# A change to a kernel

A Trainium2 kernel in raw Bass. Each change is traced through the code before it is run; then its result is given, and at the end why.

## The inputs

From the reference program:

~~~python
D_MODEL = 2048
BATCH = 1
SEQ = 512
DEPTH = 2
DEC_BATCH = 8
DEC_SEQ = 1
PAST_LEN = 4096
PAGE_SIZE = 128
HEAD_DIM = 128
H_HG = 4
H_ML = 6
H_RT = 6
W_HG = H_HG * HEAD_DIM
W_ML = H_ML * HEAD_DIM
W_RT = H_RT * HEAD_DIM
D_MIX = W_HG + W_ML + W_RT
CONV_W = 4
HG_CHUNK = 16
CHUNK = 64
ROPE_BASE = 10000.0
EPS = 1e-6
COL_SIZES = (W_HG, W_HG, W_HG,
             W_ML, W_ML, W_ML, H_ML, H_ML,
             W_RT, W_RT, W_RT,
             D_MIX)
N_IN = sum(COL_SIZES)
kernel_name = 'hymba_hgrn2_mlstm_retnet_step'
_drawn_inputs = setup_inputs
def setup_inputs(seed: int = 0) -> dict:
    key = jax.random.key(seed)
    ks = jax.random.split(key, 24)
    def nrm(k, shape, s):
        return s * jax.random.normal(k, shape, dtype=jnp.float32)
    return {
        'x_prompt': nrm(ks[0], (BATCH, SEQ, D_MODEL), 1.0),
        'x_sample': nrm(ks[1], (DEC_BATCH, DEC_SEQ, D_MODEL), 1.0),
        'state_hgrn': nrm(ks[2], (DEPTH, DEC_BATCH, H_HG, HEAD_DIM, HEAD_DIM), 0.5),
        'state_mlstm_C': nrm(ks[3], (DEPTH, DEC_BATCH, H_ML, HEAD_DIM, HEAD_DIM), 0.5),
        'state_mlstm_n': nrm(ks[4], (DEPTH, DEC_BATCH, H_ML, HEAD_DIM), 0.5),
        'state_mlstm_m': nrm(ks[5], (DEPTH, DEC_BATCH, H_ML), 1.0),
        'state_mlstm_conv': nrm(ks[6], (DEPTH, DEC_BATCH, CONV_W - 1, 2 * W_ML), 1.0),
        'state_ret': nrm(ks[7], (DEPTH, DEC_BATCH, H_RT, HEAD_DIM, HEAD_DIM), 0.5),
        'c_prompt': nrm(ks[8], (BATCH, D_MODEL), 1.0),
        'c_sample': nrm(ks[9], (DEC_BATCH, D_MODEL), 1.0),
        'g_norm': 1.0 + nrm(ks[10], (DEPTH, D_MODEL), 0.02),
        'w_ada': nrm(ks[11], (DEPTH, D_MODEL, 3 * D_MODEL), 0.5 * D_MODEL ** -0.5),
        'b_ada': nrm(ks[12], (DEPTH, 3 * D_MODEL), 0.02),
        'w_in': nrm(ks[13], (DEPTH, D_MODEL, N_IN), D_MODEL ** -0.5),
        'hgrn_lb': nrm(ks[14], (DEPTH, W_HG), 1.0),
        'mlstm_conv_w': nrm(ks[15], (DEPTH, CONV_W, 2 * W_ML), CONV_W ** -0.5),
        'mlstm_conv_b': nrm(ks[16], (DEPTH, 2 * W_ML), 0.02),
        'mlstm_b_i': nrm(ks[17], (DEPTH, H_ML), 0.1),
        'mlstm_b_f': jnp.linspace(3.0, 6.0, H_ML, dtype=jnp.float32)[None, :] + nrm(ks[18], (DEPTH, H_ML), 0.1),
        'mlstm_skip': 1.0 + nrm(ks[19], (DEPTH, W_ML), 0.02),
        'w_gn': 1.0 + nrm(ks[20], (DEPTH, D_MIX), 0.02),
        'w_out': nrm(ks[21], (DEPTH, D_MIX, D_MODEL), D_MIX ** -0.5),
        'g_final': 1.0 + nrm(ks[22], (D_MODEL,), 0.02),
    }
def setup_inputs(seed=0):
    import zlib
    import numpy as np
    out = dict(_drawn_inputs(seed))
    spreads = {}
    factors = {'mlstm_skip': 8.0, 'w_gn': 8.0, 'g_final': 2.826}
    for name, (base, spread) in spreads.items():
        noise = np.random.default_rng([zlib.crc32(name.encode()), seed]).standard_normal(out[name].shape)
        drawn = base * np.exp(spread * noise) if base else spread * noise
        out[name] = __import__('jax').numpy.asarray(drawn.astype(out[name].dtype))
    for name, factor in factors.items():
        out[name] = (out[name] * factor).astype(out[name].dtype)
    return out
~~~

## The kernel

This version passes the check below. Parts that the changes do not touch are left out, as marked.

~~~python
from contextlib import ExitStack
import numpy as np
import concourse.bass as bass
from concourse import mybir
F32 = mybir.dt.float32
F32R = mybir.dt.float32r
U8 = mybir.dt.uint8
ALU = mybir.AluOpType
ACT = mybir.ActivationFunctionType
P = 128
DEPTH, D, T, NS, HD = 2, 2048, 512, 8, 128
KB = D // P
TOK = T + NS
HALF = TOK // 2
# ... lines 15 to 26 left out
PAD = CONV_W - 1
# ... lines 28 to 30 left out
LEVELS = 7
ADA_N = 512
ADA_GROUPS = 2 * D // ADA_N
ADA_K = 2
ADA_PIECES = KB // ADA_K
ADA_SLOTS = 5
# ... lines 37 to 43 stand in the diff
LOW_FIRST = 4
TILES = 4 * NH + KB
R_GN, R_SKIP, R_CW = 0, NH, NH + H_ML
# ... lines 47 to 53 left out
C_ONE = C_SUM + 9
# ... lines 55 to 69 left out
def constants():
# ... lines 71 to 75 left out
    lm = np.zeros((128, LEVELS * 128), f)
    for v in range(LEVELS):
# ... lines 78 to 102 left out
def program(nc, x_prompt, x_sample, st_hg, st_c, st_n, st_m, st_conv, st_rt, c_prompt, c_sample, g_norm,
# ... lines 104 to 106 left out
    with ExitStack() as ctx:
        def sb(name, *shape, dt=F32):
            return ctx.enter_context(nc.sbuf_tensor(name, list(shape), dt))
        def sem(name):
            return ctx.enter_context(nc.semaphore(name))
        pj = ctx.enter_context(nc.psum_tensor("pj", [P, 4, 512], F32))
        mx = ctx.enter_context(nc.psum_tensor("mx", [P, 4, 512], F32))
        cst = sb("cst", P, N_CST)
        lmask = sb("lmask", P, LEVELS * 128, dt=U8)
        with nc.sbuf_tensor("rows", [P, 2 * KB * TOK], F32) as rows_t:
            pass
        hh = sb("hh", P, KB, TOK, dt=F32R)
# ... lines 119 to 126 stand in the diff
        x0, x1 = xv[:, 0:PAD + TOK], xv[:, PAD + TOK:2 * (PAD + TOK)]
        v, q, k = (xv[:, 2 * PAD + m * TOK:2 * PAD + (m + 1) * TOK] for m in (2, 3, 4))
        t1, t2, t3, t4 = (sb(n, P, TOK) for n in ("t1", "t2", "t3", "t4"))
        with nc.sbuf_tensor("whi_third", [P, LEVELS * T], F32R) as third_t:
            pass
        whi_third = third_t[:, T * 2 + 384:T * 2 + 384 + KB * P]
        lev = sb("lev", P, LEVELS, T)
        qd, dt = sb("qd", P, T), sb("dt", P, T)
        z, zw = sb("z", P, TOK), sb("zw", P, TOK)
        a = t1[:, 0:T].rearrange("p (c t) -> p c t", c=NC)
        kt = t2[:, 0:T].rearrange("p (c t) -> p c t", c=NC)
# ... lines 138 to 140 left out
        with nc.sbuf_tensor("wlo_third", [P, KB * P], F32R) as wlo_third:
            pass
# ... lines 143 to 147 left out
        levf = lev[:].rearrange("p a b -> p (a b)")
        q_pairs = levf[:, 0:2 * HD]
        rope_t = levf[:, 2 * HD:2 * HD + 2 * TOK]
        iw = levf[:, 2 * HD + 2 * TOK:2 * HD + 2 * TOK + T]
        with nc.sbuf_tensor("spare_piece", [P, D], F32) as spare_t:
            pass
# ... lines 154 to 167 left out
        gate_a = levf[:, LEVELS * T - 512:LEVELS * T]
# ... lines 169 to 189 left out
        def y_tile(n):
            return (x0, x1)[n][:, 0:TOK] if n < 2 else (t1, t2, t3, t4)[n % 4][:]
        ident = cst[:, C_ID:C_ID + 128]
        ones = cst[:, C_ONE:C_ONE + 128]
        pair = cst[0:GR, C_PAIR:C_PAIR + 2]
        ssum = cst[:, C_SUM:C_SUM + 9]
# ... lines 196 to 202 stand in the diff
        gate_used, gate_added, gate_tr, gate_ready = sem("gate_used"), sem("gate_added"), sem("gate_tr"), sem("gate_ready")
        ada_used = sem("ada_used")
        adb_in = [sem(f"adb_in{j}") for j in range(ADA_SLOTS)]
        raw_in = [sem(f"raw_in{j}") for j in range(2)]
        hi_done, lo_done = sem("hi_done"), sem("lo_done")
# ... lines 208 to 213 left out
        xt_ready, xt_taken = sem("xt_ready"), sem("xt_taken")
        silu_log, silu_sig, silu_exp = sem("silu_log"), sem("silu_sig"), sem("silu_exp")
        sct_made, sct_ready, sct_taken = sem("sct_made"), sem("sct_ready"), sem("sct_taken")
        init_done, lb_diff, lb_ln = sem("init_done"), sem("lb_diff"), sem("lb_ln")
        lb_log, lb_exp = sem("lb_log"), sem("lb_exp")
        prm_tr, prm_taken = sem("prm_tr"), sem("prm_taken")
# ... lines 220 to 225 stand in the diff
        head_done = sem("head_done")
        ps = {n: sem("p_" + n) for n in ("score", "tr", "u", "o", "back", "cback",
# ... lines 228 to 237 left out
        fin_act, fin_dve = sem("fin_act"), sem("fin_dve")
        half_done = sem("half_done")
# ... lines 240 to 250 stand in the diff
        FIN_BANKS = (mx[:, 0], mx[:, 1], pj[:, 0], pj[:, 1], mx[:, 2], pj[:, 2], pj[:, 3])
        def fin_place(i):
            return i % 5 if i < FIN_EARLY else (i - FIN_EARLY + 5) % 7
# ... lines 254 to 262 left out
        def scorec(l, h, x):
            per = [LEVELS + 1 if k == "hg" else 1 for k in KINDS]
            return l * sum(per) + sum(per[:h]) + x
        def fold(m):
            if m == 0:
                return t3[:, 0:T]
            if m == LEVELS:
# ... lines 270 to 273 left out
        def ada_slot(piece):
            s = piece % ADA_SLOTS
            first = 2 * ADA_N * s if s < 3 else (2 * (PAD + TOK) if s == 3 else 0)
            at = (levf if s < 3 else xv)[:, first:first + 2 * ADA_N]
            return at.rearrange("p (k n) -> p k n", k=ADA_K)
        def ada_quarter(piece_pair):
# ... lines 280 to 292 stand in the diff
            return 3 * (h - FIRST_ML) + x
        def head_of(l, h):
            kind = KINDS[h]
            i = KINDS[:h].count(kind)
# ... lines 297 to 311 left out
        def _(e):
            def load(t, par, src):
                e.wait_ge(lo_done, t - 1)
                for b in range(2):
                    e.dma_start(raw[:, 2 * par + b, :].rearrange("p (k n) -> p k n", k=KB // 2),
                                src[:, b * KB // 2:(b + 1) * KB // 2, :]).then_inc(raw_in[par], 16)
            def params(l):
                for r0, r1, src in (
                        (R_GN, R_SKIP, w_gn[l].rearrange("(r d) -> r d", d=HD)),
                        (R_SKIP, R_CW, skip[l].rearrange("(r d) -> r d", d=HD)),
                        (R_CW, R_CB, conv_w[l].rearrange("j (r d) -> (j r) d", d=HD)),
                        (R_CB, R_NORM, conv_b[l].rearrange("(r d) -> r d", d=HD)),
                        (R_NORM, R_LB, g_norm[l].rearrange("(r d) -> r d", d=HD)),
                        (R_LB, N_PRM, hgrn_lb.rearrange("l (r d) -> (l r) d", d=HD))):
                    e.dma_start(prow[r0:r1, :], src).then_inc(prm_in, 16)
                e.dma_start(brow[0:3 * KB, :], b_ada[l].rearrange("(r d) -> r d", d=HD)).then_inc(prm_in, 16)
                e.dma_start(brow[3 * KB:N_BIAS, :], g_final.rearrange("(r d) -> r d", d=HD)).then_inc(prm_in, 16)
            def first_tiles(l, tiles=(0, 1)):
                for j in tiles:
                    col = COLS[KINDS[0]][j]
                    for b in range(2):
                        e.dma_start(raw[:, 2 * j + b, :].rearrange("p (k n) -> p k n", k=KB // 2),
                                    w_in[l].rearrange("(k p) n -> p k n", p=P)[:, b * KB // 2:(b + 1) * KB // 2, col:col + HD]
                                    ).then_inc(raw_in[j], 16)
            def first_piece(p):
                at = piece_at[piece_slot[p]]
# ... lines 338 to 345 stand in the diff
                src = w_ada[0].rearrange("(k p) n -> p k n", p=P)[:, ks * i:ks * (i + 1), c0:c0 + count * P]
                e.dma_start(at.rearrange("p (k n) -> p k n", k=ks), src).then_inc(piece_in[piece_slot[p]], 16)
            e.dma_start(cst[:], cst_d).then_inc(const_in, 16)
            e.dma_start(crow[0:1, :], c_prompt).then_inc(c_in, 16)
# ... lines 350 to 365 stand in the diff
                wo = w_out[l].rearrange("(k p) n -> p k n", p=P)
                if l:
# ... lines 368 to 416 left out
                if l == 0:
                    e.wait_ge(lm_taken, 1)
# ... lines 419 to 422 left out
                for h in range(NH):
# ... lines 424 to 437 left out
                    if h == 0:
                        if l == 0:
                            e.wait_ge(piece_used, FIRST_PIECES)
# ... lines 441 to 448 left out
                    def gate_load(x):
# ... lines 450 to 452 left out
                        if session == 0:
                            e.wait_ge(prm_taken, 2 * (l + 1))
# ... lines 455 to 457 left out
                        for j, at in enumerate((gate_a, gate_b)):
                            e.dma_start(at, w_ada[l].rearrange("(k p) n -> p k n", p=P)
                                        [:, 2 * k + j, 2 * D + 512 * block:2 * D + 512 * (block + 1)]).then_inc(gate_in[j], 16)
# ... lines 461 to 468 left out
                    for j in range(2):
                        if (l, h, j) == (0, 0, 0):
                            continue
                        if h + 1 < NH:
                            nk, ni = KINDS[h + 1], KINDS[:h + 1].count(KINDS[h + 1])
# ... lines 474 to 490 left out
                def ada_load(piece):
                    if piece == 4:
                        e.wait_ge(out_added, l * KB + 2)
                    if piece >= ADA_SLOTS:
                        e.wait_ge(ada_used, piece - ADA_SLOTS + 1)
                    n, s = divmod(piece, ADA_PIECES)
                    e.dma_start(ada_slot(piece), w_ada[1].rearrange("(k p) n -> p k n", p=P)
                                [:, ADA_K * s:ADA_K * (s + 1), n * ADA_N:(n + 1) * ADA_N]).then_inc(adb_in[piece % ADA_SLOTS], 16)
                def ada_loads(first, quarters):
                    if l:
                        return first
                    upto = min(2 * sum(ada_quarter(p) < quarters for p in range(ADA_PAIRS)) + ADA_SLOTS, 2 * ADA_PAIRS)
                    for piece in range(first, upto):
                        ada_load(piece)
                    return max(first, upto)
# ... lines 506 to 511 left out
                if l == 0:
                    for piece in range(4):
                        ada_load(piece)
# ... lines 515 to 519 left out
                for n in range(2, KB):
# ... lines 521 to 525 left out
                    if n == 4 and l + 1 < DEPTH:
                        params(l + 1)
                    if n >= KB - 2 and l + 1 < DEPTH:
                        e.wait_ge(lo_done, (l + 1) * TILES - (KB - 1 - n))
                        first_tiles(l + 1, (n - KB + 2,))
# ... lines 531 to 542 left out
        def _(e):
            def low(t, par):
# ... lines 545 to 547 left out
                w = raw[:, 2 * par:2 * par + 2, :].rearrange("p a b -> p (a b)")
# ... lines 549 to 551 left out
                last.then_inc(lo_done, 1)
# ... lines 553 to 569 left out
        def _(e):
            def quarter(par, part, ready=None, parts=4):
                for kb in range(KB // parts * part, KB // parts * (part + 1)):
                    if ready is not None:
                        ready(kb)
                    for b in range(2):
                        for m, (w, x) in enumerate(((whi, hh), (wlo, hh), (whi, hl))):
                            last = e.matmul(pj[:, 2 * par + b, 0:HALF], w[:, par, kb * P:(kb + 1) * P],
                                            x[:, kb, b * HALF:(b + 1) * HALF],
# ... lines 579 to 589 left out
            last.then_inc(sct_ready, 1)
# ... lines 591 to 593 left out
            last.then_inc(sct_ready, 1)
# ... lines 595 to 600 left out
            e.wait_ge(sct_made, 1)
            e.wait_ge(sct_taken, 1)
            def norm(n):
                e.wait_ge(prm_taken, 4 if n else 2)
                for m, src in enumerate((zw, z)):
                    e.wait_ge(sq_acc, 2 * n + m + 1)
                    for b in range(2):
# ... lines 608 to 613 stand in the diff
                    e.wait_ge(prm_in, 128)
                    tr(mx[:, 1, 0:N_PRM], prow[0:N_PRM, :], N_PRM)
                    tr(mx[:, 1, 128:128 + N_BIAS], brow[0:N_BIAS, :], N_BIAS).then_inc(prm_tr, 1)
# ... lines 617 to 620 left out
                def first_piece(p):
                    block, which, i, ks = piece_of(p)
                    u = 2 * block + which
                    n, pieces = column_block(u)[2:]
                    e.wait_ge(piece_in[piece_slot[p]], 16 * (loads_of(p) + 1))
                    if i == 0 and u >= 2:
                        e.wait_ge(mod_made, u - 1)
                    for x in range(ks):
                        w = piece_at[piece_slot[p]].rearrange("p (k c j n) -> p k j c n", k=ks, j=4, n=P)[:, x]
                        for j in range(4):
                            last = e.matmul(mx[32 * j:32 * j + 32, 2 + which, 0:n].rearrange("p (c n) -> p c n", n=P),
                                            sct[:, ks * i + x, :], w[:, j], start=(i == 0 and x == 0), stop=(p == pieces - 1 and x == ks - 1))
                    last.then_inc(piece_used, 1)
                def block_columns(u):
                    e.wait_ge(block_taken, u + 1)
                    for c in range(0, column_block(u)[2], P):
                        last = tr(mx[:, 2 + u % 2, c:c + P], (qd, dt)[u % 2][:, c:c + P], P)
                    last.then_inc(block_tr, 1)
# ... lines 639 to 655 left out
                def ada_pair(pair):
# ... lines 657 to 661 left out
                    for piece in (2 * pair, 2 * pair + 1):
                        e.wait_ge(adb_in[piece % ADA_SLOTS], 16 * (piece // ADA_SLOTS + 1))
                        for j in range(ADA_K):
                            kb = ADA_K * (piece % ADA_PIECES) + j
                            r = 32 * (kb % 4)
                            last = e.matmul(mx[r:r + 32, n % 2, :], sct[:, kb, :], ada_slot(piece)[:, j, :],
                                            start=(kb < 4), stop=(kb >= KB - 4))
                        last.then_inc(ada_used, 1)
# ... lines 670 to 684 stand in the diff
                def tile(t, j, g, hooks):
                    tile_wait(t + j, j, g)
                    for part in range(8):
                        last = quarter(j % 2, part, parts=8)
                        if part == 7:
                            last.then_inc(tile_done, 1)
                        elif part % 2 and j == 3 and g % NH == NH - 1:
                            last.then_inc(z_quarter, 1)
                        for hook in hooks.get(part, ()):
                            hook()
                def third(t, g):
                    e.wait_ge(hi_done, t + 1)
                    for m, (w, x) in enumerate(((whi_third, hh), (whi_third, hl), (wlo[:, 0, :], hh))):
                        if m == 2:
                            e.wait_ge(lo_done, t + 1)
                        for kb in range(KB):
                            for b in range(2):
                                last = e.matmul(mx[:, b, 0:HALF], w[:, kb * P:(kb + 1) * P], x[:, kb, b * HALF:(b + 1) * HALF],
                                                start=(kb == 0 and m == 0), stop=(kb == KB - 1 and m == 2))
                    last.then_inc(tile_done, 1)
                def third_block(kb):
                    for b in range(2):
                        for m, (w, x) in enumerate(((whi_third, hh), (wlo_third, hh), (whi_third, hl))):
                            last = e.matmul(mx[:, b, 0:HALF], w[:, kb * P:(kb + 1) * P], x[:, kb, b * HALF:(b + 1) * HALF],
                                            start=(kb == 0 and m == 0), stop=(kb == KB - 1 and m == 2))
                    return last
                def by_pass(t, par, hooks):
                    e.wait_ge(hi_done, t + 1)
                    e.wait_ge(taken, 3)
                    for m, (w, x) in enumerate(((whi, hh), (whi, hl), (wlo, hh))):
                        if m == 2:
                            e.wait_ge(lo_done, t + 1)
                        for kb in range(KB):
                            for b in range(2):
                                last = e.matmul(pj[:, 2 * par + b, 0:HALF], w[:, par, kb * P:(kb + 1) * P],
                                                x[:, kb, b * HALF:(b + 1) * HALF],
# ... lines 721 to 725 left out
                def pair_block(kb):
                    firsts = [first for first, _ in FIRST_BLOCKS] if l == 0 else [0, 8]
                    if kb in firsts:
                        e.wait_ge(hs_ready, l * len(FIRST_BLOCKS) + firsts.index(kb) + 1)
                    e.wait_ge(h_ready, l * KB + kb + 1)
                    return [quarter(par, kb, parts=KB) for par in range(2)]
# ... lines 732 to 779 stand in the diff
                    for kb in range(KB):
                        last = pair_block(kb)
# ... lines 782 to 788 stand in the diff
                    e.wait_ge(head_done, l * NH + 2)
                    e.wait_ge(gates_in, (l + 1) * 64)
# ... lines 791 to 797 left out
                def forget_rows():
                    e.wait_ge(gsem["both"], l + 1)
                    for b in range(2):
                        last = e.matmul(mx[0:H_ML, 1 + b, 0:HALF], cst[0:2 * H_ML, C_ID + H_ML:C_ID + 2 * H_ML],
                                        g_both[:, b * HALF:(b + 1) * HALF], start=True, stop=True)
# ... lines 803 to 815 left out
                def hooks_of(h):
# ... lines 817 to 828 left out
                        def k_rows():
                            kw = kdec(LEVELS) if kind == "hg" else k
# ... lines 831 to 860 left out
                        def level_scores(vs_range):
                            def run():
                                for lv in vs_range:
# ... lines 864 to 866 left out
                                    else:
                                        e.wait_ge(vs["lev"], n * LEVELS + (lv + 1))
                                    if lv >= 3:
                                        e.wait_ge(vs["pred"], n * (LEVELS + 1) + (lv - 2))
                                    bank = (lv + 1) % 4
                                    for c in range(NC):
                                        for b in range(1 if lv + 1 == LEVELS else 2):
                                            s0 = c * CH + 64 * b
                                            t0_ = s0 + 64 if lv + 1 == LEVELS else s0
# ... lines 876 to 966 left out
                def out_part(n, part):
                    if part == 0:
                        e.wait_ge(lo_done, t0 + 4 * NH + n + 1)
# ... lines 970 to 984 left out
                def out_pass(m):
# ... lines 986 to 988 left out
                    if m == 2:
                        e.wait_ge(lo_done, t0 + 4 * NH + 3)
                    w, x = ((whi, hh), (whi, hl), (wlo, hh))[m]
                    for kb in range(KB):
                        for b in range(2):
                            last = e.matmul(pj[:, b, 0:HALF], w[:, 0, kb * P:(kb + 1) * P], x[:, kb, b * HALF:(b + 1) * HALF],
# ... lines 995 to 997 left out
                for n in range(KB if l == 0 else KB - 1):
                    for part in range(0 if n > 1 else 3, 3 if n == 2 else 4):
                        if n == 2:
                            out_pass(part)
                        else:
                            out_part(n, part)
                        if l == 0 and (n, part) == (10, 3):
                            e.wait_ge(gate_ready, 1)
                            params_next()
                        if l == 0:
                            for pair in range(ADA_PAIRS):
                                if n > 1 and ada_quarter(pair) == 4 * n + part - 6 + (n == 2):
                                    ada_pair(pair)
                if l == 0:
                    ada_pair(ADA_PAIRS - 2)
                    norm(1)
                    ada_pair(ADA_PAIRS - 1)
                    ada_columns(ADA_GROUPS - 1, (qd, dt), 1, 0)
            def turned(i):
# ... lines 1017 to 1021 left out
                elif fin_place(i) > 4:
# ... lines 1023 to 1028 left out
            def fin_sums(half):
                for b in ((0, 1), (2, 3, 4))[half]:
                    r = NS if b == 4 else P
                    for m, src in enumerate((zw, z)):
                        e.wait_ge(fin_acc, m * (half + 1) + 1)
                        last = e.matmul(mx[0:r, 3, b:b + 1], src[:, b * P:b * P + r], ones[:, 0:1], start=(m == 0), stop=(m == 1))
                last.then_inc(fin_sum, 1)
            def last_tile(b, kbs):
                for kb in kbs:
                    for m, (w, x) in enumerate(((whi, hh), (whi, hl), (wlo, hh))):
                        last = e.matmul(pj[:, 2 + b, 0:HALF], w[:, 1, kb * P:(kb + 1) * P], x[:, kb, b * HALF:(b + 1) * HALF],
                                        start=(kb == 0 and m == 0), stop=(kb == KB - 1 and m == 2))
                return last
            e.wait_ge(lo_done, DEPTH * TILES)
# ... lines 1043 to 1059 left out
        def _(e):
            def act(out, in_, func, **kw):
                return e.activation(out, in_, func, **kw)
            e.preload_act_table_set("natural_log_exp_and_others")
            e.drain().then_inc(taken, 2)
            e.wait_ge(sct_ready, 1)
            c_cols, c_log = t1[:, 0:9 * KB], t2[:, 0:9 * KB]
# ... lines 1067 to 1074 left out
            e.wait_ge(sct_ready, 2)
# ... lines 1076 to 1079 left out
            def high(t, half, par, used=True):
                e.wait_ge(raw_in[par], half * 32)
                if used:
                    e.wait_ge(tile_done, t - 1)
                act(high_of(t), raw[:, 2 * par:2 * par + 2, :].rearrange("p a b -> p (a b)"), ACT.Copy).then_inc(hi_done, 1)
            def high_o(l, kb):
                act(hh[:, kb, :], o[:, kb, :], ACT.Copy).then_inc(o_hi, 1)
            def norm(n):
                e.wait_ge(sq_sum, n + 1)
                for b in range(2):
                    act(t3[:, b * HALF:(b + 1) * HALF], mx[:, 3 * b if n else b, 0:HALF], ACT.Ln, scale=1.0 / D, bias=eps)
                e.drain()
                act(t3[:], t3[:], ACT.Exp, scale=-0.5).then_inc(rs_made, 1)
            def params(bank):
                act(prm[:], mx[:, bank, 0:N_PRM], ACT.Copy).then_inc(prm_taken, 1)
                act(bia[:], mx[:, bank, 128:128 + N_BIAS], ACT.Copy).then_inc(prm_taken, 1)
            def block_take(u):
                n, pieces = column_block(u)[2:]
                e.wait_ge(piece_used, pieces)
                if u >= 2:
                    e.wait_ge(block_tr, u - 1)
                act((qd, dt)[u % 2][:, 0:n], mx[:, 2 + u % 2, 0:n], ACT.Copy).then_inc(block_taken, 1)
            def ada_take(n, at, banks, before):
                e.wait_ge(ada_used, (before + n + 1) * ADA_PIECES)
                if n >= 2:
                    e.wait_ge(ada_sum, before + n - 1)
# ... lines 1106 to 1116 stand in the diff
                    for j in range(2):
                        high(l * TILES + j, l * TILES // 2 + 1, j)
                    norm(l)
                    ada_take(ADA_GROUPS - 1, (qd, dt), mx, 0)
# ... lines 1121 to 1131 stand in the diff
                    e.wait_ge(lb_diff, 1)
                    act(lbc[:, 2, :], lbc[:, 2, :], ACT.Exp, scale=-1.0)
                    e.drain()
# ... lines 1135 to 1137 left out
                def gate_logs():
# ... lines 1139 to 1145 left out
                    act(g_f.rearrange("p (b t) -> p b t", b=2), mx[0:H_ML, 1:3, 0:HALF], ACT.Copy)
# ... lines 1147 to 1160 left out
                def head(h):
                        kind, i, n, g, t0 = head_of(l, h)
                        hc = hc2[:, g % 2]
                        def take(j, dst, off, scale=1.0, swapped=None):
# ... lines 1165 to 1167 left out
                            for b in range(2):
                                cs = slice(b * HALF, (b + 1) * HALF)
                                last = act(dst[:, off + b * HALF:off + (b + 1) * HALF], src[b][:, 0:HALF],
                                           ACT.Copy, scale=scale)
                                if swapped is not None:
                                    act(swapped[0:64, cs], src[b][64:128, 0:HALF], ACT.Copy, scale=scale)
                                    last = act(swapped[64:128, cs], src[b][0:64, 0:HALF], ACT.Copy, scale=scale)
                            last.then_inc(taken, 1)
                            if h or j > 1:
                                high(t + 2, (t + 2) // 2 + 1, j % 2)
                            elif j == (0 if l else 1):
                                high(t0 + 3, (t0 + 3) // 2 + 1, 1)
                        def by_four(ap):
                            return ap.rearrange("p m (j x) -> p m j x", x=ap.shape[2] // 4)[:, :, :, 0:2]
                        def rows(scaled):
# ... lines 1183 to 1185 left out
                            vqk = xv[:, 2 * (PAD + TOK):2 * (PAD + TOK) + 3 * TOK].rearrange("p (m t) -> p m t", m=3)[:, :, T:TOK]
# ... lines 1187 to 1211 left out
                        def silu(dst, src, name, count):
                            e.wait_ge(vs[name], n + 1)
                            log1p_exp(dst, src).then_inc(as_["lg"], 1)
                            e.wait_ge(vs["ls"], count)
# ... lines 1216 to 1225 left out
                        elif kind == "ml":
# ... lines 1227 to 1229 left out
                            silu(t3[:], t1[:], "conv_q", 2 * n + 1)
# ... lines 1231 to 1234 left out
                            silu(t4[:], t2[:], "conv_k", 2 * n + 2)
                            take(2, v, 0)
                            rows("ml")
                        else:
# ... lines 1239 to 1241 left out
                            log1p_exp(t1[:], f).then_inc(as_["l1"], 1)
                            e.wait_ge(vs["d1"], n + 1)
                            act(t3[:], t2[:], ACT.Exp)
# ... lines 1245 to 1261 left out
                        log1p_exp(zw[:], z[:]).then_inc(as_["lgz"], 1)
# ... lines 1263 to 1274 left out
                        act(zw[:], zw[:], ACT.Exp).then_inc(as_["z"], 1)
# ... lines 1276 to 1279 left out
                for n in range(2, KB + 2):
                    if n < KB:
                        t = l * TILES + 4 * NH + n
                        high(t, t // 2 + 1, n % 2)
                    if l == 0:
                        if n == 11:
                            e.wait_ge(prm_tr, 2)
                            params(3)
# ... lines 1288 to 1290 left out
            for half in range(2):
                e.wait_ge(fin_sum, half + 1)
                parts = ((slice(0, P), slice(2 * half, 2 * half + 2)), (slice(0, NS), slice(4, 5)))[0:half + 1]
                for r, cs in parts:
                    act(sm[r, cs], mx[r, 3, cs], ACT.Ln, scale=1.0 / D, bias=eps[r])
# ... lines 1296 to 1304 left out
        def _(e):
            def tt(out, a_, b_, op):
                return e.tensor_tensor(out, a_, b_, op)
            def ts(out, a_, s1, s2, op0, op1=None):
                return e.tensor_scalar(out, a_, s1, s2, op0, op1) if op1 is not None else e.tensor_scalar(out, a_, s1, None, op0)
# ... lines 1310 to 1315 left out
            def chunk_sums(out, a_, r):
                for c in range(NC):
                    cs = slice(c * CH, (c + 1) * CH)
                    e.tensor_tensor_scan(out[:, cs], ones[r, :], a_[:, cs], 0.0, ALU.mult, ALU.add)
            M, A_, S_, MAX, MIN = ALU.mult, ALU.add, ALU.subtract, ALU.max, ALU.min
# ... lines 1321 to 1329 left out
            e.sem_inc(head_done, 1)
            e.wait_ge(silu_log, 1)
            c_cols, c_log = t1[:, 0:9 * KB], t2[:, 0:9 * KB]
# ... lines 1333 to 1336 left out
            e.drain().then_inc(sct_made, 1)
            def square(n, add=True):
                tt(zw[:] if n == 0 else z[:], o[:, n, :], o[:, n, :], M)
                e.drain()
                if n and add:
# ... lines 1342 to 1352 stand in the diff
                def add_block(u):
                    first, count, n, _pieces = column_block(u)
                    k0 = KB * (u % 2) + first
                    e.wait_ge(block_tr, u + 1)
# ... lines 1357 to 1364 stand in the diff
                else:
                    adds = mx[:, 2, 0:18 * KB].rearrange("p (k s) -> p k s", s=9)
                    e.wait_ge(ada_sum, ADA_GROUPS - 1)
                    e.wait_ge(prm_taken, 4)
                    tt(mod[:, 0:2 * KB - 4, :], adds[:, 0:2 * KB - 4], bias2[:, 0:2 * KB - 4], A_)
                    e.drain()
                    stt(ag[:, 0:KB - 4], mod[:, KB:2 * KB - 4, :], 1.0, prm2[:, 0:KB - 4], A_, M)
                    e.drain()
                hs_all = t4[:, 0:KB * NS].rearrange("p (k s) -> p k s", s=NS)
                if l:
                    tt(hs_all[:, 0:KB - 4], o[:, 0:KB - 4, T:TOK], ag[:, 0:KB - 4, 1:9], M)
                    e.drain()
                    e.wait_ge(rs_made, l + 1)
                else:
                    tt(hs_all, o[:, :, T:TOK], bc(t3[:, T:TOK], 1, KB), M)
                    e.drain()
# ... lines 1381 to 1386 stand in the diff
                        e.drain()
                        stt(ag[:, ks], mod[:, KB + first:KB + first + count, :], 1.0, prm2[:, ks], A_, M)
                        e.drain()
                    elif part:
                        e.wait_ge(ada_sum, ADA_GROUPS)
                        tt(mod[:, 2 * KB - 4:2 * KB, :], mx[:, 1, 9 * (2 * KB - 4):18 * KB].rearrange("p (k s) -> p k s", s=9), bias2[:, 2 * KB - 4:2 * KB], A_)
                        e.drain()
                        stt(ag[:, KB - 4:KB], mod[:, 2 * KB - 4:2 * KB, :], 1.0, prm2[:, KB - 4:KB], A_, M)
# ... lines 1395 to 1398 left out
                    stt(t1[:, 0:T], o[:, first, 0:T], ag[:, first, 0:1], t3[:, 0:T], M, M).then_inc(hn_ready, 1)
                    tt(hs, hs, bc(t3[:, T:TOK], 1, 8) if l else ag[:, ks, 1:9], M)
                    e.drain()
                    tt(hs, hs, mod[:, ks, 1:9], A_)
# ... lines 1403 to 1407 left out
                    for kb in range(first, first + count + 1):
                        if first < kb < first + count:
                            stt((t1, t2)[kb % 2][:, 0:T], o[:, kb, 0:T], ag[:, kb, 0:1], t3[:, 0:T], M, M).then_inc(hn_ready, 1)
                        if kb > first:
                            e.wait_ge(h_hi, l * KB + kb)
                            stt(hl[:, kb - 1, 0:T], (t1, t2)[(kb - 1) % 2][:, 0:T], mod[:, kb - 1, 0:1],
                                hh[:, kb - 1, 0:T].bitcast(F32), A_, S_).then_inc(h_ready, 1)
# ... lines 1415 to 1436 left out
                def gate_scans():
# ... lines 1438 to 1441 left out
                    e.tensor_tensor_scan(g_m[:, 0:T], g_f[:, 0:T], g_i[:, 0:T], 0.0, A_, MAX)
                    tt(g8[:, 6, :], g_f[:, T:TOK], m6[:], A_)
# ... lines 1444 to 1446 left out
                def gate_logarithms():
# ... lines 1448 to 1456 left out
                    tt(g4[:, 2, :], g4[:, 1, :], g4[:, 0, :], A_)
                    tt(iw6.rearrange("p (c t) -> p c t", c=NC), r6.rearrange("p (c t) -> p c t", c=NC),
                       bc(g4[:, 0, :], 2, CH), A_)
                    tt(g_src[:, 0:T].rearrange("p (c t) -> p c t", c=NC), g_u[:, 0:T].rearrange("p (c t) -> p c t", c=NC),
                       bc(g4[:, 1, :], 2, CH), A_)
# ... lines 1462 to 1482 left out
                def gate_sums(h):
                    if h >= FIRST_ML:
                        e.wait_ge(gate_used, l * SESSIONS + min(session_of(h, 3), SESSIONS))
                    for x in range(3 if h >= FIRST_ML else 0):
                        session = session_of(h, x)
                        if session < SESSIONS:
                            block, src = session // 8, mx[:, 3, x * P:(x + 1) * P]
                            if session % 8:
                                tt(gate_sum[:, block, :], gate_sum[:, block, :], src, A_)
# ... lines 1492 to 1494 left out
                for h in range(NH):
# ... lines 1496 to 1573 left out
                        else:
# ... lines 1575 to 1606 left out
                            e.sem_inc(vs["qk"], 1)
                            for lv in range(LEVELS):
                                e.wait_ge(ps["score"], scorec(l, h, lv + 2))
                                q_step(lv + 1)
                                e.drain().then_inc(vs["lev"] if lv + 1 < LEVELS else vs["kw"], 1)
# ... lines 1612 to 1626 left out
                            e.sem_inc(vs["a"], 1)
# ... lines 1628 to 1753 left out
                for n in range(KB if l == 0 else KB - 1):
# ... lines 1755 to 1768 left out
                    if l < DEPTH - 1:
                        if n >= KB - 2:
                            e.sem_inc(sq_acc, 1)
                    else:
                        if n == KB - 2:
                            e.sem_inc(fin_acc, 1)
# ... lines 1775 to 1779 left out
            def scaled_copies(first, last):
                for i in range(first, last, 2):
                    b, r = FIN[i][0], fin_rows(i)
                    e.wait_ge(fin_t, i + 1)
                    ts(fin_out(i), fin_bank(i)[r], sm[r, b:b + 1], None, M).then_inc(fin_dve, 1)
# ... lines 1785 to 1831 left out
~~~

## The check

Each version is built for the chip and then run in the instruction-level simulator with its race detector on. The run must end, and the outputs must be finite and agree with the reference within bounds. A version can fail by a data race, a semaphore race, a deadlock, NaN or inf, wrong values, a read of memory that it has not written, or a refusal by the build. The simulator fills memory that was never written with NaN and refuses most reads of bytes that still belong to an earlier tile. The race detector takes semaphore waits and drains, with what follows from them, as order. Queue order serves between TensorE's matmuls and transposes, except in the row-tile case below; on another engine it does not order a compute instruction's write after an earlier compute instruction's read, whatever the distance. It also counts as data races, when nothing orders them, two engines on one PSUM bank and 32-partition quadrant, reads included; two matmuls from different row tiles of one tiling mode into one bank and quadrant; and two Pool instructions in which different Q7 cores both read or both write the same 16 partitions, the cores being counted from each operand's start partition. A wait on an engine's compute instruction covers its earlier compute instructions. Most reads of SBUF or PSUM bytes last written under another tensor's name are refused, padding included.

## Change 1, to the kernel above

~~~diff
--- before.py
+++ after.py
@@ -37,7 +37,8 @@
 ADA_PAIRS = ADA_GROUPS * ADA_PIECES // 2
 ADA_LATE = 2
 FIRST_PIECES = 32
-FIRST_BLOCKS = ((0, 8), (8, 4), (12, 4))
+FIRST_BLOCKS = ((0, 4), (4, 4), (8, 4), (12, 4))
+ACT_SQUARES = 8
 SESSIONS = 32
 RAW = 4
 LOW_CUT = 4
@@ -119,8 +120,6 @@
         hl = sb("hl", P, KB, TOK, dt=F32R)
         o = sb("o", P, KB, TOK)
         raw = sb("raw", P, RAW, KB * P // 2)
-        with nc.sbuf_tensor("weight_pieces", [P, 4 * KB * P], F32) as pieces_t:
-            pass
         whi = sb("whi", P, 2, KB * P, dt=F32R)
         wlo = sb("wlo", P, 2, KB * P, dt=F32R)
         xv = sb("xv", P, 2 * (PAD + TOK) + 3 * TOK)
@@ -196,7 +195,7 @@
         spare = sem("spare")
         lm_taken, const_in, x_in, prm_in, gates_in = sem("lm_taken"), sem("const_in"), sem("x_in"), sem("prm_in"), sem("gates_in")
         c_in, lm_in = sem("c_in"), sem("lm_in")
-        piece_in = [sem(f"piece_in{j}") for j in range(14)]
+        piece_in = [sem(f"piece_in{j}") for j in range(10)]
         piece_used, block_taken, block_tr, mod_made = sem("piece_used"), sem("block_taken"), sem("block_tr"), sem("mod_made")
         gate_in = [sem(f"gate_in{j}") for j in range(2)]
         rows_saved, rows_in = sem("rows_saved"), sem("rows_in")
@@ -220,6 +219,7 @@
         ada_taken, ada_sum = sem("ada_taken"), sem("ada_sum")
         rs_made = sem("rs_made")
         sq_acc, sq_sum = sem("sq_acc"), sem("sq_sum")
+        sq_made = sem("sq_made")
         h_hi, hn_ready, h_ready, hs_ready = sem("h_hi"), sem("hn_ready"), sem("h_ready"), sem("hs_ready")
         taken = sem("taken")
         out_added = sem("out_added")
@@ -240,11 +240,8 @@
         xrow = rows_t[:, 0:4 * D].rearrange("p (b d) -> p b d", b=4)
         half_h = KB * TOK // 2
         crow, srow = rows_t[0:9, 2 * half_h:2 * half_h + D], rows_t[0:NS, 2 * half_h + D:2 * half_h + 2 * D]
-        piece_at = [raw[:, 2 * j:2 * j + 2, :].rearrange("p a b -> p (a b)") for j in range(2)]
-        piece_at += [pieces_t[:, j * D:(j + 1) * D] for j in range(4)]
-        piece_at += [rows_t[:, x:x + D] for x in (0, D, 8 * TOK, 12 * TOK, 24 * TOK, 28 * TOK)]
-        piece_at += [xv[:, 0:D], spare_t[:]]
-        piece_slot = [0, 1, 2, 3, 4, 5, 10, 11, 12, 13, 6, 7, 8, 9, 10, 11, 12, 13, 8, 9, 10, 11, 12, 13, 9, 11, 12, 13, 9, 11, 12, 13]
+        piece_at = [rows_t[:, kb * TOK:kb * TOK + D] for kb in range(0, 2 * KB, 4)] + [xv[:, 0:D], spare_t[:]]
+        piece_slot = [6, 7, 8, 9, 4, 5, 0, 1, 2, 3, 6, 7, 8, 9, 5, 1, 2, 3, 6, 7, 8, 9, 2, 6, 3, 7, 8, 9, 3, 7, 8, 9]
         yrow, ysrow = xrow, srow
         FIN = [(b, m) for b in (0, 1, 4, 2, 3) for m in range(4)]
         FIN_EARLY = 8
@@ -280,13 +277,14 @@
             pair = piece_pair | 1
             return 3 + pair * 53 // 29 if pair < ADA_PAIRS - ADA_LATE else 4 * KB - 6
         def piece_of(piece):
-            if piece < 16:
-                return 0, piece // 8, piece % 8, 2
-            return 1 + (piece - 16) // 8, piece // 4 % 2, piece % 4, 4
+            return piece // 8, piece // 4 % 2, piece % 4, 4
         def column_block(u):
             first, count = FIRST_BLOCKS[u // 2]
-            pieces = 8 * (u + 1) if u < 2 else 16 + 4 * (u - 1)
-            return first, count, count * P // 4, pieces
+            return first, count, count * P // 4, 4 * (u + 1)
+        def square_of(kb):
+            if kb < KB - 6:
+                return (t1, t2)[kb % 2][:]
+            return levf[:, (kb - KB + 6) * TOK:(kb - KB + 7) * TOK]
         def loads_of(piece):
             return piece_slot[:piece].count(piece_slot[piece])
         def session_of(h, x):
@@ -338,8 +336,10 @@
                 earlier = [x for x in range(p) if piece_slot[x] == piece_slot[p]]
                 if earlier:
                     e.wait_ge(piece_used, earlier[-1] + 1)
-                elif piece_slot[p] in (6, 7, 8, 9):
+                elif piece_slot[p] < 4:
                     e.wait_ge(xt_ready, KB)
+                elif piece_slot[p] < 6:
+                    e.wait_ge(sct_ready, 2)
                 block, which, i, ks = piece_of(p)
                 first, count = FIRST_BLOCKS[block]
                 c0 = which * D + first * P
@@ -350,16 +350,14 @@
             e.dma_start(crow[1:9, :], c_sample).then_inc(c_in, 16)
             e.dma_start(srow, x_sample.rearrange("b t d -> (b t) d")).then_inc(x_in, 16)
             e.dma_start(xrow, x_prompt[0].rearrange("(b p) d -> p b d", p=P)).then_inc(x_in, 16)
+            params(0)
+            first_tiles(0)
             for p in range(FIRST_PIECES):
                 first_piece(p)
-                if p == 5:
-                    params(0)
-                if p == 11:
+                if p == 15:
+                    e.wait_ge(sq_sum, 1)
                     e.dma_start(levf[:, 0:LEVELS * 128], lm_d).then_inc(lm_in, 16)
                 if p == 9:
-                    e.wait_ge(piece_used, 2)
-                    first_tiles(0)
-                if p == 15:
                     load(2, 0, w_in[0].rearrange("(k p) n -> p k n", p=P)[:, :, COLS[KINDS[0]][2]:COLS[KINDS[0]][2] + HD])
             for l in range(DEPTH):
                 wi = w_in[l].rearrange("(k p) n -> p k n", p=P)
@@ -608,6 +606,16 @@
                         last = e.matmul(mx[:, 3 * b if n else b, 0:HALF], ones, src[:, b * HALF:(b + 1) * HALF],
                                         start=(m == 0), stop=(m == 1))
                 last.then_inc(sq_sum, 1)
+            def norm_first():
+                e.wait_ge(prm_taken, 2)
+                for kb in range(KB - 4, KB):
+                    e.wait_ge(sq_made, ACT_SQUARES - KB + kb + 1)
+                    for b in range(2):
+                        e.matmul(mx[:, b, 0:HALF], ones, square_of(kb)[:, b * HALF:(b + 1) * HALF], start=(kb == KB - 4), stop=False)
+                e.wait_ge(sq_acc, 2)
+                for b in range(2):
+                    last = e.matmul(mx[:, b, 0:HALF], ones, zw[:, b * HALF:(b + 1) * HALF], start=False, stop=True)
+                last.then_inc(sq_sum, 1)
             for l in range(DEPTH):
                 t0 = l * TILES
                 def params():
@@ -670,15 +678,16 @@
                     if n and pair % 4 == 1:
                         ada_columns(n - 1, (qd, dt), 2, 0)
                 if l == 0:
-                    for p in range(16):
+                    params()
+                    for p in range(7):
                         first_piece(p)
-                        if p == 9:
+                        if p == 5:
                             block_columns(0)
-                            params()
-                        if p == 12:
-                            norm(0)
+                    norm_first()
+                    first_piece(7)
                     block_columns(1)
-                    first_piece(16)
+                    first_piece(8)
+                    first_piece(9)
                 def tile_wait(t, j, g):
                     e.wait_ge(lo_done, t + 1)
                     e.wait_ge(taken, g * 4 + (j + 1))
@@ -732,48 +741,54 @@
                 tile_wait(t0, 0, l * NH)
                 tile_wait(t0 + 1, 1, l * NH)
                 if l == 0:
-                    pair_block(0)
+                    for kb in range(4):
+                        pair_block(kb)
+                    for p in (10, 11):
+                        first_piece(p)
+                    e.wait_ge(lo_done, 3)
+                    third_block(0)
+                    block_columns(2)
+                    for p in range(12, 15):
+                        first_piece(p)
+                        third_block(p - 11)
+                    first_piece(15)
+                    first_piece(16)
+                    block_columns(3)
+                    pair_block(4)
                     first_piece(17)
-                    pair_block(1)
+                    pair_block(5)
                     first_piece(18)
-                    pair_block(2)
+                    pair_block(6)
+                    third_block(4)
                     first_piece(19)
-                    pair_block(3)
+                    pair_block(7)
                     first_piece(20)
-                    e.wait_ge(lo_done, 3)
-                    e.wait_ge(rs_made, 1)
-                    third_block(0)
+                    block_columns(4)
+                    third_block(5)
                     first_piece(21)
-                    pair_block(4)
+                    third_block(6)
                     first_piece(22)
-                    third_block(1)
+                    third_block(7)
                     first_piece(23)
-                    pair_block(5)
-                    third_block(2)
-                    block_columns(2)
-                    block_columns(3)
                     first_piece(24)
-                    pair_block(6)
+                    block_columns(5)
+                    pair_block(8)
                     first_piece(25)
-                    third_block(3)
+                    pair_block(9)
                     first_piece(26)
-                    pair_block(7)
+                    pair_block(10)
                     first_piece(27)
-                    third_block(4)
-                    block_columns(4)
-                    pair_block(8)
+                    pair_block(11)
                     first_piece(28)
-                    pair_block(9)
+                    block_columns(6)
                     first_piece(29)
-                    third_block(5)
                     first_piece(30)
-                    third_block(6)
+                    third_block(8)
                     first_piece(31)
-                    pair_block(10)
-                    block_columns(5)
-                    pair_block(11)
-                    for kb in range(7, 10):
-                        third_block(kb)
+                    third_block(9)
+                    block_columns(7)
+                    third_block(10)
+                    third_block(11)
                     for kb in range(12, KB):
                         last = pair_block(kb)
                 else:
@@ -782,7 +797,7 @@
                 last[0].then_inc(tile_done, 1)
                 last[1].then_inc(tile_done, 1)
                 if l == 0:
-                    for kb in range(10, KB):
+                    for kb in range(12, KB):
                         last = third_block(kb)
                     last.then_inc(tile_done, 1)
                 def gate_rows_project():
@@ -1106,11 +1121,15 @@
                 act(at[n % 2][:, 0:512], banks[:, n % 2, :], ACT.Copy).then_inc(ada_taken, 1)
             for l in range(DEPTH):
                 if l == 0:
-                    block_take(0)
                     e.wait_ge(prm_tr, 1)
                     params(1)
-                    for j in range(2):
-                        high(j, 1, j, False)
+                    high(0, 1, 0, False)
+                    e.wait_ge(sct_made, 1)
+                    e.drain()
+                    for kb in range(KB - ACT_SQUARES, KB):
+                        act(square_of(kb), o[:, kb, :], ACT.Square).then_inc(sq_made, 1)
+                    high(1, 1, 1, False)
+                    block_take(0)
                     norm(0)
                     block_take(1)
                 else:
@@ -1121,11 +1140,11 @@
                 for kb in range(KB):
                     e.wait_ge(hn_ready, l * KB + kb + 1)
                     act(hh[:, kb, 0:T], (t1, t2)[kb % 2][:, 0:T], ACT.Identity, bias=mod[:, kb, 0:1]).then_inc(h_hi, 1)
-                    if l == 0 and kb == 2:
+                    if l == 0 and kb == 3:
                         high(2, 2, 0, False)
-                    if l == 0 and kb in (7, 11):
-                        block_take(2 if kb == 7 else 4)
-                        block_take(3 if kb == 7 else 5)
+                    if l == 0 and kb in (3, 7, 11):
+                        block_take(kb // 4 * 2 + 2)
+                        block_take(kb // 4 * 2 + 3)
                     if l and kb == KB - 1:
                         high(l * TILES + 2, l * TILES // 2 + 2, 0, False)
                 if l:
@@ -1342,11 +1361,14 @@
                     tt(zw[:], zw[:], z[:], A_)
                     e.drain()
             e.wait_ge(sct_taken, 1)
-            for kb in range(KB):
+            for kb in range(KB - ACT_SQUARES):
                 e.wait_ge(xt_taken, kb + 1)
-                square(kb, kb < KB - 1)
-                if kb >= KB - 2:
-                    e.sem_inc(sq_acc, 1)
+                square(kb)
+            for kb in range(KB - ACT_SQUARES, KB - 4):
+                e.wait_ge(sq_made, ACT_SQUARES - KB + kb + 1)
+                tt(zw[:], zw[:], square_of(kb), A_)
+                e.drain()
+            e.sem_inc(sq_acc, 2)
             for l in range(DEPTH):
                 bias2 = bc(bia[:, 0:3 * KB], 2, 9)
                 prm2 = bc(prm[:, R_NORM:R_NORM + KB], 2, 9)
@@ -1357,8 +1379,6 @@
                     tt(mod[:, k0:k0 + count, :], mx[:, 2 + u % 2, 0:n].rearrange("p (k x) -> p k x", x=32)[:, :, 0:9],
                        bias2[:, k0:k0 + count], A_).then_inc(mod_made, 1)
                 if l == 0:
-                    e.wait_ge(lm_in, 16)
-                    ts(lmask[:], levf[:, 0:LEVELS * 128], 0.5, None, ALU.is_gt).then_inc(lm_taken, 1)
                     e.wait_ge(prm_taken, 2)
                     add_block(0)
                     e.wait_ge(rs_made, 1)
@@ -1381,6 +1401,9 @@
                 for part, (first, count) in enumerate(FIRST_BLOCKS if l == 0 else ((0, 8), (8, 8))):
                     ks = slice(first, first + count)
                     if l == 0:
+                        if part == 2:
+                            e.wait_ge(lm_in, 16)
+                            ts(lmask[:], levf[:, 0:LEVELS * 128], 0.5, None, ALU.is_gt).then_inc(lm_taken, 1)
                         if part:
                             add_block(2 * part)
                         add_block(2 * part + 1)
~~~

### Trace

1. Hunks in order.
- FIRST_BLOCKS becomes four blocks of 4; ACT_SQUARES = 8.
- `pieces_t` goes. `piece_in` has 10 entries, and `sq_made` is new.
- `piece_at` becomes eight slices of `rows_t`, then `xv[:, 0:D]`, then `spare_t`; `piece_slot` is new.
- `piece_of` and `column_block` become uniform: 4 pieces per u. `square_of` places squares in t1, t2 and levf.
- Sync: slots under 4 wait for `xt_ready` 16, slots 4 and 5 for `sct_ready` 2. `params(0)` and `first_tiles(0)` go first, `load(2)` moves to p 9, and the mask load moves to p 15 behind `sq_sum`.
- PE: `norm_first`, `params()` first, new interleaving, and `e.wait_ge(rs_made, 1)` removed.
- ACT: eight Square activations, new places for high and block_take.
- DVE: eight own squares, four adds, `sem_inc(sq_acc, 2)`, lmask moved to part 2.

2. Bounds of the slots. `rows_t` has 2·16·520 = 16640 words. Slots start at 0, 2080, 4160, 6240, 8320, 10400, 12480 and 14560; the last ends at 16608, inside. The tensor was allocated just before `hh`, so slots 0 to 3 lie on hh blocks 0-3, 4-7, 8-11, 12-15, and slots 4 to 7 on the same blocks of hl. A piece is 4·512 = 2048 words = D, and `"p (k c j n)"` with k=4, j=4, n=128 gives c=1, as n = 128.

3. Do first loads overwrite input rows? xrow is words 0 to 8191 (slots 0-3): pieces 6 to 9 wait `xt_ready` 16. crow is 8320 to 10367 (slot 4) and srow 10368 to 12415 (slot 5): both wait `sct_ready` 2. The transposes that carry the second `last.then_inc(sct_ready, 1)` are left out; ACT's `wait_ge(sct_ready, 2)` and DVE's `wait_ge(sct_taken, 1)` before the squares fit a second increment on the sample rows' transposes. Slots 6 and 7 start at 12480, beyond srow. Slots 8 and 9 were loaded with no wait before as well.

4. Are slots rewritten while h is being stored there? Uses by slot: 0: piece 6; 4: piece 4; 1: 7, 15; 5: 5, 14; 2: 8, 16, 22; 6: 0, 10, 18, 23; 3: 9, 17, 24, 28; 7: 1, 11, 19, 25, 29. Block 0 of h needs `add_block(1)`, hence block_tr 2, issued after piece 7: slots 0 and 4 are done. Block 1 needs block_tr 4, issued after piece 16; slots 1 and 5 end with 15 and 14. Block 2 needs block_tr 6, after piece 24; slots 2 and 6 end with 22 and 23. Block 3 needs block_tr 8, after piece 31; slots 3 and 7 end with 28 and 29. Reloads wait for `earlier[-1] + 1`: piece 10 for 1, piece 22 for 17, piece 31 for 28. All are reached in PE order, and one load at a time is outstanding per semaphore.

5. Squares. ACT handles kb 8 to 15: t1, t2, then levf 0 to 3119 (of 3584). c_cols and c_log also sit in t1 and t2; DVE drains into `sct_made`, and ACT waits for it, then drains, which also orders its own writes of o if ACT writes them (lines 1076-1079 are left out). DVE waits sq_made 1 to 4 for kb 8-11, PE 5 to 8 for 12-15. DVE's own 0-7 use zw and z with drains. The total is 8 + 4 + 4 = 16 squares.

6. `norm_first`: mx banks 0 and 1, start only at kb 12, stop on zw; nothing else is issued in between. Bank 1 held the parameter transposes; `prm_taken` 2 covers ACT's reading. `sq_acc` reaches 2 after a drain; layer 1 wants 3 and 4, which the two later increments give. ACT's norm(0) reads `mx[:, b]`, the same banks.

7. levf reuse. The mask DMA waits `sq_sum` 1, which follows PE's reads, and DVE's through sq_acc. whi_third is words 1408 to 3455 of the same bytes: ACT writes it in `high(2, ...)` after its own wait on `sq_sum`, and fully, under its own name. The mask occupies 0 to 895, disjoint. lmask is made at DVE part 2, and sync still waits `lm_taken` later; head work depends on h from parts 2 and 3.

8. Does removing `rs_made` expose banks 0 and 1? `third_block(0)` follows `pair_block(0)`, whose h_ready comes from DVE after `e.wait_ge(rs_made, 1)`; and lo_done 3 follows hi_done 3 on ACT, after the Ln reads. The order survives. third_block covers 0; 1-3; 4; 5-7; 8, 9; 10, 11; 12-15, each after its pair_block.

9. Banks 2 and 3. `first_piece` for u ≥ 2 waits mod_made u-1 at i = 0: piece 8 wants 1, 12 wants 2, 16 wants 3, 20 wants 4, 24 wants 5, 28 wants 6. block_columns(u) precedes piece 4u+8: 0 before 8, 1 before 12, 2 before 16, 3 before 20, 4 before 24, 5 before 28. No transpose falls in a half-filled group: at block_columns(3) (bank 3) piece 16 is in bank 2, and at block_columns(5) piece 24 is in bank 2.

10. Deadlock by hand. ACT: params, high(0), squares, high(1), block_take(0) wants piece_used 4, norm(0), block_take(1) wants 8. PE: pieces 0-5, columns 0, piece 6, norm_first, piece 7, columns 1, piece 8 wants mod_made 1, given by DVE straight after the squares. At kb 3 ACT does high(2), which needs raw_in[0] = 64: load(2) waits lo_done 1, from high(0). Then block_take(2) wants 12, and PE has done 10 and 11 before it waits for lo_done 3, so there is no cycle; block_take(3) wants 16, and PE passes 12-15 on mod_made 2. Piece 16 wants add_block(2): block_tr 3 is issued, part 0 is finished. At kb 7: takes 4 and 5 want 20 and 24; piece 24 wants add_block(4), which needs lm_in, sent after sq_sum at p 15. At kb 11: takes 6 and 7 want 28 and 32; columns 6 stand after piece 28 and pair_block(11). It drains.

11. `params()` now writes mx bank 1 right after the x transposes. Their banks are left out (595-600). Earlier, block_columns(0) stood in between, ordering it behind ACT's copies. If those transposes used bank 1, ACT's last reads would be unordered; the printed lines do not show it. The old first_piece(0) entered mx bank 2 equally unordered, which suggests pj for them. The sct banks are covered by `sct_made` and `sct_taken`.

12. prow, brow and raw: the old loads before p 5 (slots 0-5) had no waits, so moving `params(0)` forward loses no order; raw now has no piece in it, so the dropped `piece_used` 2 wait guards nothing. hs_ready is indexed by len(FIRST_BLOCKS) on PE. Square is an ordinary ACT function; the Trainium skill says cheap functions fill every table set, though it does not list Square by name among them.

13. Weighing: no fault is established. The riskiest new access is ACT's squares in levf beside the mask and whi_third, closed by the `sq_sum` waits. What remains open is the bank of step 11 and unprinted lines. The forecast is a pass.

Verdict before the run: it passes the check (chance of passing: 77 in 100).

### Result

The version passed the check. It also gave the right result on a Trainium2 chip.

## Why change 1 passed

A near version failed with a data race:

~~~text
RaceCondition: Single-core race (core 0)
READ(o) without proper synchronization with prior op WRITE(o) which is Activation instruction #19, but this READ is only synchronized with Activation instructions through #18.
Prior Instruction I-22659 : ACT Activation wait:S[xt_ready]>=13 out=[dt.float32@o_set+6240:[[8320, 128], [1, 512]]] in=[dt.float32@pj_set:[[2048, 128], [1, 512]], 0, 1, 0] func=ActivationFunctionType.Copy  update:S[xt_taken]++1
Current Instruction I-22676 : ACT Activation out=[dt.float32@lev_set+1040:[[3584, 128], [1, 520]]] in=[dt.float32@o_set+6240:[[8320, 128], [1, 520]], 0, 1, 0] func=ActivationFunctionType.Square  update:S[sq_made]++1
~~~

From that version to this one:

~~~diff
--- before.py
+++ after.py
@@ -1126,4 +1126,5 @@
                     high(0, 1, 0, False)
                     e.wait_ge(sct_made, 1)
+                    e.drain()
                     for kb in range(KB - ACT_SQUARES, KB):
                         act(square_of(kb), o[:, kb, :], ACT.Square).then_inc(sq_made, 1)
~~~

The place most easily broken is ScalarE reading back what it wrote itself. The message shows ScalarE copying `pj` into `o` with `xt_ready` and `xt_taken`; the change then lets the same engine square `o` through `act(square_of(kb), o[:, kb, :], ACT.Square).then_inc(sq_made, 1)`. Before, VectorE did all sixteen squares behind `e.wait_ge(xt_taken, kb + 1)`, a semaphore wait.

The line that keeps the new read right is `e.drain()` between `e.wait_ge(sct_made, 1)` and the loop. Without it, the message names the pair: I-22659 writes `o` at +6240 and I-22676 reads it at +6240, and the read is synchronized with Activation only through #18, while the write is #19. 6240 is 12·520, so this is block kb 12, written to `lev_set+1040`, that is (12−10)·520, as `square_of` gives. `sct_made` did not cover that write.

The deciding rule is the check's: it takes waits and drains as order. The Trainium skill's PSUM page says a drain waits for the engine to go fully idle. What the missing drain would do on a chip is not run.

The trace in hindsight. The forecast was right. Step 5 decided it: the drain "also orders its own writes of o if ACT writes them" was conditional, since those lines are left out; the message confirms that ACT writes `o`. The closing step still ranked the `levf` squares as riskiest, although the near version broke on the read of `o`.

Step 4's "one load at a time is outstanding per semaphore" speaks of the `piece_in` slots, and there it holds, since each reload waits for the earlier piece of its slot to be used.

Step 11's doubt over bank 1 is settled in the simulator: the message shows an x copy read from `pj`, and the run passed. Steps 3, 11 and 12 rested partly on left-out lines or a guess; the pass bears them out.

To carry over. When work moves onto the engine that produced its input, check that a drain or a wait that covers the producer's completion stands before the first read, since the wait that served the former reader no longer does.
